# A change to a kernel

A Trainium2 kernel in raw Bass for eight cores. Each change is traced through the code before it is run; then its result is given, and at the end why.

## The inputs

From the reference program:

~~~python
D_MODEL = 1024
BATCH = 8
SEQ = 2048
DEPTH = 1
D_MIX = D_MODEL
N_DN_HEADS = 4
DN_HEAD_DIM = 128
D_DN = N_DN_HEADS * DN_HEAD_DIM
D_SC = D_MIX - D_DN
DN_CONV = 4
SC_CONV = 3
CHUNK = 64
D_FF = 4 * D_MODEL
EPS = 1e-6
D_IN = 4 * D_DN + 2 * N_DN_HEADS + 3 * D_SC
SPLIT_OFFSETS = (3 * D_DN, 4 * D_DN, 4 * D_DN + N_DN_HEADS, 4 * D_DN + 2 * N_DN_HEADS,
                 4 * D_DN + 2 * N_DN_HEADS + D_SC, 4 * D_DN + 2 * N_DN_HEADS + 2 * D_SC)
def setup_inputs(seed: int = 0) -> dict:
    key = jax.random.key(seed)
    ks = jax.random.split(key, 20)
    L, D = DEPTH, D_MODEL
    def nrm(k, shape, scale):
        return jax.random.normal(k, shape, jnp.float32) * scale
    def gain(k, shape):
        return 1.0 + 0.02 * jax.random.normal(k, shape, jnp.float32)
    dt = jnp.exp(jax.random.uniform(ks[9], (L, N_DN_HEADS), jnp.float32,
                                    float(np.log(1e-3)), float(np.log(1e-1))))
    return {
        "x": jax.random.normal(ks[0], (BATCH, SEQ, D), jnp.float32),
        "c": jax.random.normal(ks[1], (BATCH, D), jnp.float32),
        "w_ada": nrm(ks[2], (L, D, 6 * D), 0.5 * D ** -0.5),
        "b_ada": nrm(ks[3], (L, 6 * D), 0.01),
        "pre_mix_norm_w": gain(ks[4], (L, D)),
        "post_mix_norm_w": gain(ks[5], (L, D)),
        "w_in": nrm(ks[6], (L, D, D_IN), D ** -0.5),
        "dn_conv_w": nrm(ks[7], (L, DN_CONV, 3 * D_DN), DN_CONV ** -0.5),
        "dn_a_log": jnp.log(jax.random.uniform(ks[8], (L, N_DN_HEADS), jnp.float32, 1.0, 16.0)),
        "dn_dt_bias": dt + jnp.log(-jnp.expm1(-dt)),
        "dn_norm_w": gain(ks[10], (L, DN_HEAD_DIM)),
        "sc_conv_w": nrm(ks[11], (L, SC_CONV, D_SC), SC_CONV ** -0.5),
        "w_out": nrm(ks[12], (L, D_MIX, D), D_MIX ** -0.5),
        "pre_ffn_norm_w": gain(ks[13], (L, D)),
        "post_ffn_norm_w": gain(ks[14], (L, D)),
        "w_ff1": nrm(ks[15], (L, D, D_FF), D ** -0.5),
        "w_ff2": nrm(ks[16], (L, D_FF, D), D_FF ** -0.5),
    }
~~~

## The kernel

This version passes the check below. Parts that the changes do not touch are left out, as marked.

~~~python
import contextlib
import numpy as np
import ml_dtypes
import concourse.bass as bass
import concourse.mybir as mybir
from concourse.bass_utils import run_bass_kernel_spmd
F32 = mybir.dt.float32
BF16 = mybir.dt.bfloat16
ALU = mybir.AluOpType
AF = mybir.ActivationFunctionType
NCORES = 8
SEQ = 2048
D = 1024
DIN = 3592
NH = 4
DH = 128
DFF = 4096
EPS = 1e-6
NT = SEQ // 128
GT = 4
NGR = NT // GT
GTOK = GT * 128
NEG = -1e9
WIN_C0 = [0, 512, 1024, 1536, 2056, 2568, 3080]
WIN_Q, WIN_Z, WIN_B, WIN_C, WIN_H = 0, 3, 4, 5, 6
GATE_C0 = 2048
TB = 2
NG = NT // TB
NHS = 8
NBLK = NG * 4
NPRE = 4
NACC = 3
DN_STEPS = 25
def v4(ap):
    return ap.rearrange("p (h n) -> p h n", h=4)
def bc_inner(col4):
    return col4.unsqueeze(2).to_broadcast([128, 4, 128])
def bc_mid(m):
    return m.unsqueeze(1).to_broadcast([128, 4, 128])
class Ticks:
    def __init__(self):
        self.parts = [{}, {}, {}]
        self.now = 0
        self.small = set()
    def room(self, lag):
        while any(self.now + lag + d in self.small for d in (-1, 0, 1)):
            lag += 1
        self.small.add(self.now + lag)
        return lag
    def put(self, part, lag, step):
        self.parts[part].setdefault(self.now + lag, []).append(step)
    def listed(self):
        end = max(max(p) for p in self.parts if p) + 1
        return [s for n in range(end) for p in self.parts for s in p.get(n, [])]
def spread(items, a, b):
    return [(a + (b - a) * (i + 0.5) / len(items), it) for i, it in enumerate(items)]
def order_a():
    tk = Ticks()
    def half(kind, idx, part, second):
        tk.put(0, 0, (kind, idx, part, second))
        if not second:
            return
        if kind == "q":
            g, c = idx // 12, idx % 12
            tk.put(1, 0, ("q", idx, 0, 2))
            for j in range(3):
                tk.put(1, 1 + j, ("q", idx, 0, 3 + j))
            tk.put(1, 4, ("q", idx, 0, 6))
            tk.put(1, 5, ("q", idx, 0, 7))
            if c < 8 and c % 2 == 1:
                tk.put(1, 6, ("ssq", g * 4 + c // 2, 0, 0))
                tk.put(1, tk.room(7), ("ssq", g * 4 + c // 2, 0, 1))
            if c == 7:
                for k in range(3):
                    tk.put(1, 10 + k, ("gb", g, 0, k))
                lag = tk.room(13)
                for k in range(3):
                    tk.put(1, lag + k, ("gb", g, 0, 3 + k))
        elif kind == "z":
            tk.put(1, 0, ("z", idx, 0, 2))
            tk.put(1, 0, ("z", idx, 0, 3))
        elif kind == "sc":
            tk.put(1, 0, ("sc", idx, part, 2))
            if part == 1:
                for j in range(3):
                    tk.put(1, 1 + j, ("sc", idx, 1, 3 + j))
        elif kind == "op":
            tk.put(1, 0, ("op", idx, part, 2))
    def ln_group(g, at, gap):
        for p in range(2):
            t0 = g * GT + 2 * p
            base = at + p * 4 * gap
            for a in range(2):
                for k in range(3):
                    tk.put(1, base + a * gap + k, ("ln", t0 + a, 0, k))
            tk.put(1, base + 2 * gap + 2, ("ht", t0 // 2, 0, 0))
            tk.put(0, base + 2 * gap + 3, ("ht", t0 // 2, 0, 1))
    delta = sorted([(t * DN_STEPS / 2.0 + k, t, k) for t in range(NT) for k in range(DN_STEPS)])
    ln_group(0, 0, 3)
    tk.now += 22
    at, ready, cur = 0, [], None
    for r in range(NGR + 1):
        more = r < NGR
        units = []
        if more:
            tk.put(0, 0, ("gates", r, 0, 0))
            tk.small.add(tk.now)
            units += spread([("q", r * 12 + c, 0) for c in range(12)], 0, 0.85)
        if r > 0:
            ss = []
            for i in range(4 * r - 4, 4 * r):
                ss += [("sc", i, 0), ("sc", i, 1), ("z", i, 0), ("sc", i, 2)]
            units += spread(ss, 0, 0.9)
        units = [it for _, it in sorted(units)]
        if r + 1 < NGR:
            ln_group(r + 1, 2, 6 if r > 0 else 3)
        ada = [("ada", j, 0, 0) for j in range(4, 12)] if r == 1 else []
# ... lines 118 to 123 left out
        while units or cur or at < n_dn or ada or side or (ready and not more):
# ... lines 125 to 127 left out
                cur = None
            else:
                late = any(u[0] == "sc" for u in units)
                due = [x for x in ready if x[0] <= tk.now and not (x[1][1] // GT == r - 1 and (late or n < 54))]
                if due and (not units or (n // 2) % 4 == 3):
                    cur = due[0][1]
                    ready.remove(due[0])
                elif units:
                    cur = units.pop(0)
                if cur:
                    half(*cur, 0)
            if ada and n % 4 == 2:
                tk.put(1, tk.room(0), ada.pop(0))
            if side and n >= 6 and not (units and side[0][0][1] > 0):
                for step in side.pop(0):
# ... lines 143 to 173 left out
OA = order_a()
OB = order_b()
RING = {}
# ... lines 177 to 179 left out
RING_USER = {n: key for key, n in RING.items()}
RING_DONE = {}
# ... lines 182 to 185 left out
PRE_USE = {}
# ... lines 187 to 189 left out
PRE_USER = {n: key for key, n in PRE_USE.items()}
ACC_USE = {}
# ... lines 192 to 194 left out
ACC_USER = {n: key for key, n in ACC_USE.items()}
T0_USE = [(_s[0], _s[1]) for _s in OA if (_s[0] == "ht" and _s[3] == 0) or (_s[0] == "dn" and _s[3] == 24) or (_s[0] == "lnb" and _s[3] == 7 and _s[1] % 2 == 0)]
T1_USE = [(_s[0], _s[1]) for _s in OA if (_s[0] == "ht" and _s[3] == 0) or (_s[0] == "dn" and _s[3] == 2) or (_s[0] == "lnb" and _s[3] == 7 and _s[1] % 2 == 0)]
SM_AT = {}
# ... lines 199 to 201 left out
PE_MARKS = ["gr", "tr", "mk", "kk", "qk", "x0"]
# ... lines 203 to 205 left out
ACT_MARKS = ["egr", "DT", "X0"]
# ... lines 207 to 209 left out
DVE_MARKS = ["vk", "qke", "BT", "att", "W0"] + ["Y%d" % _k for _k in range(1, 7)] + ["r", "S", "ov", "on", "onz"]
POOL_MARKS = ["grep", "dg", "pw"]
PE_AT = {m: i + 1 for i, m in enumerate(PE_MARKS)}
ACT_AT = {m: i + 1 for i, m in enumerate(ACT_MARKS)}
DVE_AT = {m: i + 1 for i, m in enumerate(DVE_MARKS)}
POOL_AT = {m: i + 1 for i, m in enumerate(POOL_MARKS)}
PD_FILLS = ["gr", "kk", "qk", "x0"]
# ... lines 217 to 219 left out
PD_FREED = {"gr": ("act", "DT"), "kk": ("dve", "BT"), "qk": ("dve", "att"), "x0": ("act", "X0"),
            "s1": ("dve", "r"), "pr": ("act", "vn"), "o": ("dve", "on"), "s3": ("dve", "S")}
for _k in range(1, 7):
    PD_FREED.update({"y%d" % _k: ("dve", "Y%d" % _k), "x%d" % _k: ("act", "X%d" % _k), "w%d" % _k: ("act", "W%d" % _k)})
PD_NO = {m: i for i, m in enumerate(PD_FILLS)}
FF_AT = [next(s for s in OA if s[0] == "dn" and s[1:] == (15, 0, 0)), [s for s in OA if s[0] == "sc" and s[2:] == (2, 2)][-1]]
def build_program():
    nc = bass.Bass("TRN2", target_bir_lowering=False)
    def din(name, shape, dt=F32):
        return nc.dram_tensor(name, list(shape), dt, kind="ExternalInput").ap()
    x_d = din("x", [SEQ, D])
    ccol_d = din("ccol", [128, 8])
    wada_d = din("w_ada", [D, 6 * D]).rearrange("(kc p) n -> p kc n", p=128)
# ... lines 233 to 238 left out
    win_d = din("w_in", [D, DIN]).rearrange("(kc p) n -> p kc n", p=128)
# ... lines 240 to 250 left out
    out_d = nc.dram_tensor("out", [SEQ, D], F32, kind="ExternalOutput").ap()
    st = contextlib.ExitStack()
    with st:
        TOTAL = 212736
        arena_t = st.enter_context(nc.sbuf_tensor("arena", [128, TOTAL // 2], BF16))
        class Arena:
            def __init__(self, base, size):
                self.base, self.size, self.cur = base, size, 0
            def alloc(self, nbytes, dt=BF16):
                nbytes = (nbytes + 15) // 16 * 16
                assert self.cur + nbytes <= self.size, (self.cur, nbytes, self.size)
                off = self.base + self.cur
                self.cur += nbytes
                ap = arena_t[:, off // 2:(off + nbytes) // 2]
                return ap.bitcast(F32) if dt == F32 else ap
        P_SZ, R1_SZ, R3_SZ, A_SZ = 16 * 1024, 64 * 1024, 34 * 1024, 64 * 1024
        BS_SZ = TOTAL - (P_SZ + R1_SZ + R3_SZ + A_SZ)
        R1_BASE, R3_BASE, A_BASE, BS_BASE = P_SZ, P_SZ + R1_SZ, P_SZ + R1_SZ + R3_SZ, P_SZ + R1_SZ + R3_SZ + A_SZ
        AP_ = Arena(0, P_SZ)
        R1 = arena_t[:, R1_BASE // 2:R3_BASE // 2]
        R3 = arena_t[:, R3_BASE // 2:A_BASE // 2]
        RA = arena_t[:, A_BASE // 2:BS_BASE // 2]
        WIN_BYTES = 8 * DIN * 2
        A1t = Arena(R1_BASE + WIN_BYTES, R1_SZ - WIN_BYTES)
        AA = Arena(A_BASE, A_SZ)
        ABw = Arena(BS_BASE, 16 * 1024)
        ABt = Arena(BS_BASE + 16 * 1024, 12 * 1024)
        ABs = Arena(BS_BASE + 28 * 1024, BS_SZ - 28 * 1024)
        pbanks = [st.enter_context(nc.psum_tensor("pb%d" % i, [128, 512], F32)) for i in range(6)]
        pbanks = [t[:, :] for t in pbanks]
        ptbs = [st.enter_context(nc.psum_tensor("ptb%d" % i, [128, 1024], BF16)) for i in range(2)]
        ptbs = [t[:, :] for t in ptbs]
        PD = [pbanks[2:4], pbanks[4:6]]
# ... lines 284 to 307 left out
        ysq = AP_.alloc(128, F32)
        win_s = [R1[:, i * 4096:(i + 1) * 4096].rearrange("p (k n) -> p k n", k=8) for i in range(7)]
        wgate_s = R1[:, 7 * 4096:7 * 4096 + 64].rearrange("p (k n) -> p k n", k=8)
        wout_s = ABw.alloc(16 * 1024).rearrange("p (k n) -> p k n", k=8)
        bst = Arena(BS_BASE, 2048).alloc(2048, F32)
        wst = [R3[:, i * 4096:(i + 1) * 4096].rearrange("p (k n) -> p k n", k=8) for i in range(4)]
        o17 = R3.rearrange("p (k n) -> p k n", k=8)
        ocatT = o17[:, :, 128:128 + SEQ]
        yT = o17[:, :, 0:SEQ]
        qkvT = [AA.alloc(12 * GTOK * 2).rearrange("p (c n) -> p c n", c=12)]
        hT3 = AA.alloc(8 * GTOK * 2).rearrange("p (k n) -> p k n", k=8)
        hTs = [ocatT[:, :, (g + 1) * GTOK:(g + 2) * GTOK] for g in range(NGR - 1)] + [hT3]
        wst2 = hT3
        PREB = (GTOK + 3) * 4
        PRE = [AA.alloc(PREB, F32) for _ in range(2)]
        ACC = [AA.alloc(GTOK * 4, F32) for _ in range(2)]
        qkvT.append(AA.alloc(12 * GTOK * 2).rearrange("p (c n) -> p c n", c=12))
        Sst = AA.alloc(2048, F32)
        XN = [ABt.alloc(2048) for _ in range(2)]
        xin = ABt.alloc(4096, F32)
# ... lines 328 to 331 left out
        SQ = SQ_r.rearrange("p (c n) -> p c n", c=2)
        gx, ax, ss = A1t.alloc(128, F32), A1t.alloc(128, F32), A1t.alloc(128, F32)
        Lk, GG = A1t.alloc(64, F32), A1t.alloc(128, F32)
        class Group:
            def __init__(self):
                self.gl, self.vks = ABs.alloc(128, F32), ABs.alloc(128, F32)
                self.bd, self.egl, self.qeps = ABs.alloc(64, F32), ABs.alloc(64, F32), ABs.alloc(64, F32)
        GRP = [Group(), Group()]
        halo = ABs.alloc(12 * 3 * 4, F32).rearrange("p (c j) -> p c j", c=12)
        halo2 = ABs.alloc(4 * 2 * 4, F32).rearrange("p (c j) -> p c j", c=4)
        SCOL = [ABs.alloc(16, F32) for _ in range(4)]
# ... lines 343 to 354 left out
                self.kdec, self.vtok = self.vk[:, 0:512], self.vk[:, 512:1024]
                self.Y = ay.alloc(1024)
                self.oc = ABs.alloc(48, F32)
        DNS = [Set(AA, AA), Set(AA, A1t)]
        ff1_s = [R1[:, i * 4096:(i + 1) * 4096].rearrange("p (k n) -> p k n", k=8) for i in range(8)]
        ff2_s = RA.rearrange("p (k n) -> p k n", k=32)
        AB2 = Arena(BS_BASE, 28 * 1024)
        XB = [None, None, AB2.alloc(4096, F32), AB2.alloc(4096, F32)]
        hidT = [AB2.alloc(NHS * TB * 128 * 2).rearrange("p (k n) -> p k n", k=NHS) for _ in range(2)]
        XB[0], XB[1] = AB2.alloc(4096, F32), AB2.alloc(4096, F32)
        RT = [AB2.alloc(2048, F32) for _ in range(2)]
        BCL = [ABs.alloc(16, F32) for _ in range(2)]
        BCE = [ABs.alloc(16, F32) for _ in range(2)]
        XN2 = [SQ_r, ACC[2].bitcast(BF16), early.bitcast(BF16)]
        ETM = [crep_r.bitcast(F32), masks_r.bitcast(F32)]
        def xn2_of(t):
            return XN2[min(t, 2)]
        def sem(name):
            return st.enter_context(nc.semaphore(name))
        const_in = [sem("const_in%d" % i) for i in range(12)]
        ones_set = sem("ones_set")
        cact_act = sem("cact_act")
        cact_dve = sem("cact_dve")
        coef_pool = sem("coef_pool")
        wst_in = [sem("wst_in%d" % i) for i in range(4)]
        wst2_in = sem("wst2_in")
        bst_in = [sem("bst_in%d" % i) for i in range(2)]
        ada_dve = sem("ada_dve")
        win_in = [sem("win_in%d" % i) for i in range(7)]
        gate_in = sem("gate_in")
        wout_in = [sem("wout_in%d" % i) for i in range(2)]
        wout_rdy = sem("wout_rdy")
        ring_pe = sem("ring_pe")
        sm_act = sem("sm_act")
        xin_in = sem("xin_in")
        ln_act = sem("ln_act")
        ln_pool = sem("ln_pool")
        ht_pe = sem("ht_pe")
# ... lines 393 to 433 left out
        ADA_POS = {0: 1, 1: 0, 3: 3, 4: 2}
        ADA_INC = {0: 1, 1: 2, 2: 2, 3: 1, 4: 2, 5: 2}
        ada_after = np.cumsum([ADA_INC[j // 2] for j in range(12)]).tolist()
        BST_USE = {j: i for i, j in enumerate([4, 5, 10, 11])}
        GBP, GBA = 11, 6
        def ring_done(kind, idx, part):
            return RING_DONE[(kind, idx, part)]
        def ring_bank(kind, idx, part):
            return pbanks[RING[(kind, idx, part)] % 2]
        def pre_of(kind, idx):
            return PRE[PRE_USE[(kind, idx)] % NPRE]
        def acc_of(kind, idx):
            return ACC[ACC_USE[(kind, idx)] % NACC]
        def mark(sems, table, size, t, m):
            return sems[t % 2], t // 2 * size + table[m]
        def pe_mark(t, m):
            return mark(d_pe, PE_AT, len(PE_MARKS), t, m)
        def act_mark(t, m):
            return mark(d_act, ACT_AT, len(ACT_MARKS), t, m)
        def dve_mark(t, m):
            return mark(d_dve, DVE_AT, len(DVE_MARKS), t, m)
        def pool_mark(t, m):
            return mark(d_pool, POOL_AT, len(POOL_MARKS), t, m)
        def set_bank(t, m):
            return PD[t % 2][(t // 2 * len(PD_FILLS) + PD_NO[m]) % 2]
        def heads():
            return [slice(h * 128, (h + 1) * 128) for h in range(NH)]
        def pre_free(eng, kind, idx):
            n = PRE_USE[(kind, idx)]
            if n < NPRE:
                return
            was, j = PRE_USER[n - NPRE]
            if was == "q":
                eng.wait_ge(qk_dve, j + 1)
                eng.wait_ge(halo_saved, j + 1)
            elif was == "z":
                eng.wait_ge(zg_dve, j + 1)
            else:
                eng.wait_ge(sc_conv1, j + 1)
                eng.wait_ge(halo2_saved, j + 1)
        def acc_free(eng, kind, idx):
            n = ACC_USE[(kind, idx)]
            if n < NACC:
                return
            was, j = ACC_USER[n - NACC]
            if was == "q":
                eng.wait_ge(qk_dve, j + 1)
            else:
                eng.wait_ge(sc_dve, j + 1)
        def old_group(eng, g, m):
            if g >= 2:
                for t in (4 * (g - 2) + 2, 4 * (g - 2) + 3):
                    eng.wait_ge(*dve_mark(t, m))
        def pe_program(pe):
            def fill(kind, idx, part):
# ... lines 489 to 497 left out
                elif was == "sc":
                    pe.wait_ge((sc_act, sc_ch, sc_dve)[at], j + 1)
                elif was == "op":
                    pe.wait_ge(yo_dve, 2 * j + at + 1)
                elif was == "ada":
                    pe.wait_ge(ada_dve, ada_after[j])
                else:
                    pe.wait_ge(sm_act, SM_AT[(was, j)])
                return pbanks[n % 2]
            def ada(j, ps):
                stg = wst[j] if j < 4 else wst2
                if j < 4:
                    pe.wait_ge(wst_in[j], 16)
                else:
                    pe.wait_ge(wst2_in, 16 * (j - 3))
                if j // 2 in (2, 5):
                    for kc in range(8):
                        i = pe.matmul(ps, lhsT=crep[:, kc, :], rhs=stg[:, kc, :], start=(kc == 0), stop=(kc == 7))
                else:
                    for fb in range(4):
                        for kc in range(8):
                            i = pe.matmul(ps[:, fb:fb + 1], lhsT=stg[:, kc, fb * 128:(fb + 1) * 128], rhs=cactb[:, kc:kc + 1],
                                          start=(kc == 0), stop=(kc == 7))
                i.then_inc(ring_pe, 1)
            def t_free(uses, n, act_side):
                if n == 0:
                    return
                was, j = uses[n - 1]
                if was == "ht":
                    pe.wait_ge(hT_act if act_side else hT_dve, 4 * (j + 1))
                elif was == "dn":
                    pe.wait_ge(*(act_mark(j, "oc") if act_side else dve_mark(j, "vk")))
                else:
                    pe.wait_ge(h2_act if act_side else h2_dve, 4)
            def lnb(t):
                pe.wait_ge(lb_act, 2 * t + 2)
                if t >= 2:
                    pe.wait_ge(h2_act, 4 * (t // 2))
                    pe.wait_ge(h2_dve, 4 * (t // 2))
                elif t == 0:
                    t_free(T0_USE, T0_USE.index(("lnb", 0)), True)
                    t_free(T1_USE, T1_USE.index(("lnb", 0)), False)
                for kc in range(8):
                    at = (kc % 4) * 256 + t % 2 * 128
                    i = pe.transpose(ptbs[kc // 4][:, at:at + 128], xn2_of(t)[:, kc * 128:(kc + 1) * 128], ident)
                i.then_inc(lb_pe, 1)
            pe.wait_ge(cact_dve, 13)
            pe.wait_ge(const_in[0], 16)
            for j in range(4):
                if j >= 2:
                    pe.wait_ge(ada_dve, ada_after[j - 2])
                ada(j, pbanks[j % 2])
            for kind, idx, part, step in OA:
                if kind == "ht" and step == 0:
                    pe.wait_ge(ln_act, 4 * idx + 4)
                    t_free(T0_USE, T0_USE.index(("ht", idx)), True)
                    t_free(T1_USE, T1_USE.index(("ht", idx)), False)
                    for a in range(2):
# ... lines 556 to 621 left out
                    def bank(m):
                        n = t // 2 * len(PD_FILLS) + PD_NO[m]
                        if n >= 2:
                            r0, was = divmod(n - 2, len(PD_FILLS))
                            eng, at = PD_FREED[PD_FILLS[was]]
                            pe.wait_ge(*(act_mark if eng == "act" else dve_mark)(2 * r0 + t % 2, at))
                        elif t < 2:
                            pe.wait_ge(ada_dve, ada_after[3])
                        return set_bank(t, m)
# ... lines 631 to 762 left out
        def act_program(act):
# ... lines 764 to 767 left out
            def lnb(t, k):
                xb, xn2 = XB[t % 4], xn2_of(t)
                bc = BCL[t % 2]
                if k == 4:
                    act.wait_ge(lb_dve, 5 * t + 5)
                    act.activation(out=xn2, in_=xb, func=AF.Square, accum_out=bc[:, 2:3]).then_inc(lb_act, 1)
                elif k == 6:
                    act.wait_ge(lb_pool, 4 * t + 4)
                    act.activation(out=xn2, in_=xb, func=AF.Identity, scale=bc[:, 3:4]).then_inc(lb_act, 1)
            def h2(g):
                act.wait_ge(lb_pe, TB * (g + 1))
                for kc in range(4):
                    act.activation(out=yT[:, kc, g * 256:(g + 1) * 256], in_=ptbs[0][:, kc * 256:(kc + 1) * 256], func=AF.Identity,
                                   bias=modc[:, 3, kc:kc + 1], scale=modc[:, 2, kc:kc + 1]).then_inc(h2_act, 1)
            for kind, idx, part, step in OA:
                if kind == "ln":
                    sc, xn = SCOL[idx % 4], XN[idx % 2]
                    if step == 0:
                        act.wait_ge(xin_in, 16 * (idx + 1))
                        if idx >= 2:
                            act.wait_ge(ht_pe, idx // 2)
                        act.activation(out=xn, in_=xin, func=AF.Square, accum_out=sc[:, 0:1]).then_inc(ln_act, 1)
                    elif step == 2:
                        act.wait_ge(ln_pool, 2 * idx + 2)
                        act.activation(out=xn, in_=xin, func=AF.Identity, scale=sc[:, 1:2]).then_inc(ln_act, 1)
                elif kind == "ht" and step == 1:
                    g = idx // 2
                    act.wait_ge(ht_pe, idx + 1)
# ... lines 796 to 827 left out
                elif kind == "gb":
                    G = GRP[idx % 2]
# ... lines 830 to 929 left out
        def dve_program(dve):
# ... lines 931 to 947 left out
            def ada(j, ps):
                vec, half = j // 2, j % 2
                had = ada_after[j] - ADA_INC[vec]
                dve.wait_ge(ring_pe, j + 1 if j < 4 else ring_done("ada", j, 0))
                if vec in (2, 5):
                    Gs = (Gm if vec == 2 else Gf)[:, half * 512:(half + 1) * 512]
                    u = BST_USE[j]
                    dve.wait_ge(bst_in[0], 16 * (u + 1))
                    dve.wait_ge(bst_in[1], 16 * (u + 1))
                    dve.tensor_tensor(out=Gs, in0=ps, in1=Gs, op=ALU.add).then_inc(ada_dve, 1)
                    dve.wait_ge(ada_dve, had + 1)
                    dve.tensor_tensor(out=Gs, in0=Gs, in1=bst, op=ALU.mult).then_inc(ada_dve, 1)
                else:
                    ci = ADA_POS[vec]
                    if j == 0:
                        for i in (9, 10, 11):
                            dve.wait_ge(const_in[i], 16)
                    dst = modc[:, ci, half * 4:(half + 1) * 4]
                    dve.tensor_tensor(out=dst, in0=ps[:, 0:4], in1=badac[:, vec, half * 4:(half + 1) * 4], op=ALU.add).then_inc(ada_dve, 1)
                    if vec in (1, 4):
                        wn = wnc[:, 0 if vec == 1 else 1, half * 4:(half + 1) * 4]
                        dve.wait_ge(ada_dve, had + 1)
                        dve.scalar_tensor_tensor(out=dst, in0=dst, scalar=1.0, in1=wn, op0=ALU.add, op1=ALU.mult).then_inc(ada_dve, 1)
# ... lines 971 to 994 left out
            def h2(g):
                dve.wait_ge(lb_pe, TB * (g + 1))
                for kc in range(4, 8):
                    dve.tensor_scalar(out=yT[:, kc, g * 256:(g + 1) * 256], in0=ptbs[1][:, (kc - 4) * 256:(kc - 3) * 256],
                                      scalar1=modc[:, 2, kc:kc + 1], scalar2=modc[:, 3, kc:kc + 1], op0=ALU.mult, op1=ALU.add).then_inc(h2_dve, 1)
            for j in range(4):
                ada(j, pbanks[j % 2])
            for kind, idx, part, step in OA:
# ... lines 1003 to 1044 left out
                elif kind == "sc" and step >= 2:
# ... lines 1046 to 1051 left out
                            dve.tensor_tensor(out=pre[:, 3:3 + GTOK], in0=ring_bank("sc", idx, 1), in1=pre[:, 3:3 + GTOK], op=ALU.mult).then_inc(sc_ch, 1)
# ... lines 1053 to 1061 left out
                    elif part == 2:
                        dve.wait_ge(ring_pe, ring_done(kind, idx, part))
                        dve.wait_ge(sc_conv1, idx + 1)
                        dve.tensor_tensor(out=ocatT[:, 4 + c, g * GTOK:(g + 1) * GTOK], in0=ring_bank("sc", idx, 2), in1=acc_of("sc", idx), op=ALU.mult).then_inc(sc_dve, 1)
                elif kind == "op":
                    if step == 0 and idx == 0 and part == 0:
                        for i in range(2):
                            dve.wait_ge(wout_in[i], 16)
                            dve.wait_ge(const_in[3], 16)
                            dve.tensor_scalar(out=wout_s[:, 0:4, i * 512:(i + 1) * 512], in0=wout_s[:, 0:4, i * 512:(i + 1) * 512], scalar1=nwc, scalar2=0.5, op0=ALU.mult, op1=ALU.mult).then_inc(wout_rdy, 1)
                    elif step == 2:
                        u = 2 * idx + part
                        dve.wait_ge(yo_act, u + 1)
                        dve.tensor_copy(out=yT[:, part * 4:(part + 1) * 4, idx * 128:(idx + 1) * 128], in_=v4(ring_bank("op", idx, part))).then_inc(yo_dve, 1)
# ... lines 1076 to 1102 left out
                        dve.tensor_tensor(out=B.att, in0=set_bank(t, "qk"), in1=B.DT, op=ALU.mult).then_inc(inc, 1)
# ... lines 1104 to 1165 left out
                            dve.wait_ge(ep_dve, 5 * t + 2 + nh)
                            dve.tensor_tensor(out=xb[:, hs], in0=xb[:, hs], in1=ETM[nh], op=ALU.add).then_inc(ep_dve, 1)
        def pool_program(pool):
            pool.memset(nhalf, -0.5).then_inc(coef_pool, 1)
            pool.memset(sgn8[:, 0:4], 1.0).then_inc(coef_pool, 1)
            pool.memset(sgn8[:, 4:8], -1.0).then_inc(coef_pool, 1)
            pool.memset(bias8[:, 4:8], 0.0).then_inc(coef_pool, 1)
            pool.memset(coef8[:, 4:8], -1.0).then_inc(coef_pool, 1)
            pool.memset(halo, 0.0).then_inc(halo_set, 1)
            pool.memset(halo2, 0.0).then_inc(halo_set, 1)
            pool.memset(Sst, 0.0).then_inc(s_set, 1)
            pool.memset(Sbf, 0.0).then_inc(s_set, 1)
            for j in range(4):
                pool.dma_start(out=wst[j], in_=wada_d[:, :, j * 512:(j + 1) * 512]).then_inc(wst_in[j], 16)
            pool.dma_start(out=wgate_s, in_=win_d[:, :, GATE_C0:GATE_C0 + 8]).then_inc(gate_in, 16)
            for i in (0, 1, 2, WIN_Z, WIN_C, WIN_H, WIN_B):
                pool.dma_start(out=win_s[i], in_=win_d[:, :, WIN_C0[i]:WIN_C0[i] + 512]).then_inc(win_in[i], 16)
            pool.dma_start(out=wst2, in_=wada_d[:, :, 4 * 512:5 * 512]).then_inc(wst2_in, 16)
            pool.wait_ge(const_in[4], 16)
            pool.tensor_copy(out=bias8[:, 0:4], in_=dtb).then_inc(coef_pool, 1)
            pool.wait_ge(cact_dve, 1)
            pool.tensor_copy(out=coef8[:, 0:4], in_=negA).then_inc(coef_pool, 1)
            pool.wait_ge(coef_pool, 7)
            pool.wait_ge(halo_set, 2)
            def root(out, in_, scale, shift, done, before):
                pool.tensor_scalar(out=out, in0=in_, scalar1=scale, scalar2=shift, op0=ALU.mult, op1=ALU.add).then_inc(done, 1)
                pool.wait_ge(done, before + 1)
                pool.tensor_tensor(out=out, in0=out, in1=nhalf[:, 0:1], op=ALU.pow).then_inc(done, 1)
            def lnb(t, k):
                bc = BCL[t % 2]
                if k == 1:
                    pool.wait_ge(lb_dve, 5 * t + 1)
                    root(bc[:, 1:2], bc[:, 0:1], 1.0 / D, EPS, lb_pool, 4 * t)
                elif k == 5:
                    pool.wait_ge(lb_act, 2 * t + 1)
                    root(bc[:, 3:4], bc[:, 2:3], 1.0 / D, EPS, lb_pool, 4 * t + 2)
            def load_ff1(i):
                pool.dma_start(out=ff1_s[i], in_=wff1_d[:, :, i * 512:(i + 1) * 512]).then_inc(ff1_in[i], 16)
            def load_ff2(i):
                pool.dma_start(out=ff2_s[:, i * 4:(i + 1) * 4, :], in_=wff2_d[:, i * 4:(i + 1) * 4, :]).then_inc(ff2_in[i], 16)
            for kind, idx, part, step in OA:
# ... lines 1207 to 1225 left out
                    pool.tensor_copy(out=pre_of("sc", idx)[:, 1:3], in_=halo2[:, c, :]).then_inc(pre2_head, 1)
# ... lines 1227 to 1229 left out
                    pool.tensor_copy(out=halo2[:, idx % 4, :], in_=pre_of("sc", idx)[:, GTOK + 1:GTOK + 3]).then_inc(halo2_saved, 1)
                elif kind == "gb":
                    G = GRP[idx % 2]
# ... lines 1233 to 1265 left out
                        pool.wait_ge(gb_pool, g0 + 10)
                        pool.tensor_tensor(out=Lk, in0=G.bd, in1=GG[:, 16:32], op=ALU.add).then_inc(gb_pool, 1)
                elif kind == "ada":
                    if idx < 11:
                        pool.wait_ge(ring_pe, ring_done("ada", idx, 0))
                        pool.dma_start(out=wst2, in_=wada_d[:, :, (idx + 1) * 512:(idx + 2) * 512]).then_inc(wst2_in, 16)
                    else:
                        pool.wait_ge(ada_dve, ada_after[11])
                        for i in range(2):
                            pool.dma_start(out=wout_s[:, :, i * 512:(i + 1) * 512], in_=wout_d[:, :, i * 512:(i + 1) * 512]).then_inc(wout_in[i], 16)
                elif kind == "lnb":
                    lnb(idx, step)
                elif kind == "dn":
                    t, g = idx, idx // GT
                    B, G, inc = DNS[t % 2], GRP[g % 2], d_pool[t % 2]
                    if step == 0:
                        pool.wait_ge(gb_pool, GBP * g + 7)
                        if t >= 2:
                            pool.wait_ge(*pe_mark(t - 2, "s3"))
                        pool.tensor_copy(out=v4(B.grep), in_=bc_inner(G.gl[:, t % GT * 8:t % GT * 8 + 4])).then_inc(inc, 1)
                    elif step == 4:
                        pool.wait_ge(*dve_mark(t, "BT"))
                        pool.affine_select(out=v4(B.BT), in_=v4(B.BT), pattern=[[0, 4], [1, 128]], compare_op=ALU.not_equal, fill=-1.0, base=0, channel_multiplier=-1).then_inc(inc, 1)
                    elif step == 22:
                        pool.wait_ge(*dve_mark(t, "ov"))
                        pool.tensor_tensor(out=B.oc[:, 8:12], in0=B.oc[:, 4:8], in1=nhalf, op=ALU.pow).then_inc(inc, 1)
                if (kind, idx, part, step) == FF_AT[0]:
                    pool.wait_ge(ring_pe, ring_done("q", 12 * NGR - 1, 0))
                    for i in range(3):
                        load_ff1(i)
                elif (kind, idx, part, step) == FF_AT[1]:
                    pool.wait_ge(sc_dve, 4 * NGR)
                    pool.wait_ge(zg_dve, NT)
                    pool.wait_ge(halo2_saved, 4 * NGR)
                    for t in range(NT - 8, NT - 4):
                        pool.wait_ge(*pe_mark(t, "qk"))
                        pool.wait_ge(*dve_mark(t, "qke"))
                    for i in (3, 4, 5, 6):
                        load_ff1(i)
                    for i in range(3):
                        load_ff2(i)
            for t in (NT - 2, NT - 1):
                pool.wait_ge(*dve_mark(t, "onz"))
                pool.wait_ge(*act_mark(t, "oc"))
            pool.wait_ge(lb_pe, TB)
            load_ff1(7)
            for i in range(3, 8):
                load_ff2(i)
            for kind, i0, i1, i2 in OB:
                if kind == "lnb":
# ... lines 1316 to 1321 left out
        def sp_program(sp):
            loads = [(ident, identb_d), (tri, tri_d), (masks, masks_d), (nwc, nw_d), (dtb, dtb_d.partition_broadcast(128)),
                     (alog, alog_d.partition_broadcast(128)), (ccol, ccol_d), (cwt, cw_d), (scwt, scw_d), (badac, badac_d), (wnc[:, 0, :], wprec_d), (wnc[:, 1, :], wpreffnc_d)]
            for i, (dst, src) in enumerate(loads):
                sp.dma_start(out=dst, in_=src).then_inc(const_in[i], 16)
            def load_b(j):
                vec, half = j // 2, j % 2
                cols = slice(half * 512, (half + 1) * 512)
                sp.dma_start(out=(Gm if vec == 2 else Gf)[:, cols], in_=bada_d[j * 512:(j + 1) * 512].partition_broadcast(128)).then_inc(bst_in[0], 16)
                sp.dma_start(out=bst, in_=(wpost_d if vec == 2 else wpostffn_d)[cols].partition_broadcast(128)).then_inc(bst_in[1], 16)
            for kind, idx, part, step in OA:
                if kind == "ln" and step == 0:
                    if idx >= 1:
                        sp.wait_ge(ln_act, 2 * idx)
                    sp.dma_start(out=xin, in_=x_d[idx * 128:(idx + 1) * 128, :]).then_inc(xin_in, 16)
                    if idx == 3:
                        load_b(4)
                elif kind == "ada" and idx in (4, 5, 10):
                    sp.wait_ge(ada_dve, ada_after[idx])
                    load_b({4: 5, 5: 10, 10: 11}[idx])
            sp.wait_ge(ln_act, 2 * NT)
            sp.wait_ge(ht_pe, NT // 2)
            for t in range(4):
                if t == 2:
                    sp.wait_ge(ring_pe, ring_done("op", NT - 1, 1))
                sp.dma_start(out=XB[t], in_=x_d[t * 128:(t + 1) * 128, :]).then_inc(xb_in[t], 16)
            for t in range(NT):
                sp.wait_ge(ep_dve, 5 * (t + 1))
                sp.dma_start(out=out_d[t * 128:(t + 1) * 128, :], in_=XB[t % 4]).then_inc(out_done[t % 4], 16)
                if t + 4 < NT:
                    sp.wait_ge(out_done[t % 4], 16 * (t // 4 + 1))
                    sp.dma_start(out=XB[t % 4], in_=x_d[(t + 4) * 128:(t + 5) * 128, :]).then_inc(xb_in[t % 4], 16)
            for i in range(4):
                sp.wait_ge(out_done[i], 16 * (NT // 4))
# ... lines 1356 to 1399 left out
def kernel(**inputs):
    nc = build_program()
    in_maps = make_in_maps(**inputs)
    res = run_bass_kernel_spmd(nc, in_maps, core_ids=list(range(NCORES)))
    return np.stack([np.asarray(r["out"], dtype=np.float32) for r in res.results], axis=0)
~~~

## The check

Each version is built for the chip and then run in the instruction-level simulator with its race detector on. The run must end, and the outputs must be finite and agree with the reference within bounds. A version can fail by a data race, a semaphore race, a deadlock, NaN or inf, wrong values, a read of memory that it has not written, or a refusal by the build. The simulator fills memory that was never written with NaN and refuses most reads of bytes that still belong to an earlier tile.

## Change 1, to the kernel above

~~~diff
--- before.py
+++ after.py
@@ -86,6 +86,7 @@
                     tk.put(1, 1 + j, ("sc", idx, 1, 3 + j))
         elif kind == "op":
             tk.put(1, 0, ("op", idx, part, 2))
+            tk.put(1, 1, ("op", idx, part, 3))
     def ln_group(g, at, gap):
         for p in range(2):
             t0 = g * GT + 2 * p
@@ -95,7 +96,9 @@
                     tk.put(1, base + a * gap + k, ("ln", t0 + a, 0, k))
             tk.put(1, base + 2 * gap + 2, ("ht", t0 // 2, 0, 0))
             tk.put(0, base + 2 * gap + 3, ("ht", t0 // 2, 0, 1))
-    delta = sorted([(t * DN_STEPS / 2.0 + k, t, k) for t in range(NT) for k in range(DN_STEPS)])
+    def place(t):
+        return t * DN_STEPS / 2.0 if t < NT - GT else (t - t % 2) * DN_STEPS / 2.0 + t % 2 * 7
+    delta = sorted([(place(t) + k, t, k) for t in range(NT) for k in range(DN_STEPS)])
     ln_group(0, 0, 3)
     tk.now += 22
     at, ready, cur = 0, [], None
@@ -110,6 +113,8 @@
             ss = []
             for i in range(4 * r - 4, 4 * r):
                 ss += [("sc", i, 0), ("sc", i, 1), ("z", i, 0), ("sc", i, 2)]
+            if not more:
+                ss.sort(key=lambda u: u[0] == "sc")
             units += spread(ss, 0, 0.9)
         units = [it for _, it in sorted(units)]
         if r + 1 < NGR:
@@ -128,7 +133,7 @@
                 cur = None
             else:
                 late = any(u[0] == "sc" for u in units)
-                due = [x for x in ready if x[0] <= tk.now and not (x[1][1] // GT == r - 1 and (late or n < 54))]
+                due = [x for x in ready if x[0] <= tk.now and not (x[1][1] // GT == r - 1 and (late or r == 1))]
                 if due and (not units or (n // 2) % 4 == 3):
                     cur = due[0][1]
                     ready.remove(due[0])
@@ -136,7 +141,7 @@
                     cur = units.pop(0)
                 if cur:
                     half(*cur, 0)
-            if ada and n % 4 == 2:
+            if ada and n % 7 == 4:
                 tk.put(1, tk.room(0), ada.pop(0))
             if side and n >= 6 and not (units and side[0][0][1] > 0):
                 for step in side.pop(0):
@@ -222,7 +227,7 @@
 for _k in range(1, 7):
     PD_FREED.update({"y%d" % _k: ("dve", "Y%d" % _k), "x%d" % _k: ("act", "X%d" % _k), "w%d" % _k: ("act", "W%d" % _k)})
 PD_NO = {m: i for i, m in enumerate(PD_FILLS)}
-FF_AT = [next(s for s in OA if s[0] == "dn" and s[1:] == (15, 0, 0)), [s for s in OA if s[0] == "sc" and s[2:] == (2, 2)][-1]]
+FF_AT = [("z", NT - GT, 0, 2), ("sc", NT - GT, 0, 2), [s for s in OA if s[0] == "sc" and s[2:] == (2, 2)][-1], ("dn", NT - 1, 0, 8)]
 def build_program():
     nc = bass.Bass("TRN2", target_bir_lowering=False)
     def din(name, shape, dt=F32):
@@ -308,7 +313,8 @@
         ysq = AP_.alloc(128, F32)
         win_s = [R1[:, i * 4096:(i + 1) * 4096].rearrange("p (k n) -> p k n", k=8) for i in range(7)]
         wgate_s = R1[:, 7 * 4096:7 * 4096 + 64].rearrange("p (k n) -> p k n", k=8)
-        wout_s = ABw.alloc(16 * 1024).rearrange("p (k n) -> p k n", k=8)
+        wout_r = ABw.alloc(16 * 1024)
+        wout_s = wout_r.rearrange("p (k n) -> p k n", k=8)
         bst = Arena(BS_BASE, 2048).alloc(2048, F32)
         wst = [R3[:, i * 4096:(i + 1) * 4096].rearrange("p (k n) -> p k n", k=8) for i in range(4)]
         o17 = R3.rearrange("p (k n) -> p k n", k=8)
@@ -317,11 +323,13 @@
         qkvT = [AA.alloc(12 * GTOK * 2).rearrange("p (c n) -> p c n", c=12)]
         hT3 = AA.alloc(8 * GTOK * 2).rearrange("p (k n) -> p k n", k=8)
         hTs = [ocatT[:, :, (g + 1) * GTOK:(g + 2) * GTOK] for g in range(NGR - 1)] + [hT3]
-        wst2 = hT3
+        wst2 = [hT3, wout_r[:, 4096:8192].rearrange("p (k n) -> p k n", k=8)]
+        xin2 = wout_r[:, 2048:4096].bitcast(F32)
         PREB = (GTOK + 3) * 4
         PRE = [AA.alloc(PREB, F32) for _ in range(2)]
         ACC = [AA.alloc(GTOK * 4, F32) for _ in range(2)]
-        qkvT.append(AA.alloc(12 * GTOK * 2).rearrange("p (c n) -> p c n", c=12))
+        late_r = AA.alloc(12 * GTOK * 2)
+        qkvT.append(late_r.rearrange("p (c n) -> p c n", c=12))
         Sst = AA.alloc(2048, F32)
         XN = [ABt.alloc(2048) for _ in range(2)]
         xin = ABt.alloc(4096, F32)
@@ -355,7 +363,13 @@
                 self.kdec, self.vtok = self.vk[:, 0:512], self.vk[:, 512:1024]
                 self.Y = ay.alloc(1024)
                 self.oc = ABs.alloc(48, F32)
+        set_base = A_BASE + AA.cur
         DNS = [Set(AA, AA), Set(AA, A1t)]
+        XE = [late_r[:, i * 2048:(i + 1) * 2048].bitcast(F32) for i in range(3)]
+        XE += [Arena(set_base + i * 4096, 4096).alloc(4096, F32) for i in range(5)]
+        assert set_base + 5 * 4096 <= A_BASE + AA.cur
+        def x_of(t):
+            return XE[t] if t < 8 else xin2 if t in (9, 11) else xin
         ff1_s = [R1[:, i * 4096:(i + 1) * 4096].rearrange("p (k n) -> p k n", k=8) for i in range(8)]
         ff2_s = RA.rearrange("p (k n) -> p k n", k=32)
         AB2 = Arena(BS_BASE, 28 * 1024)
@@ -377,7 +391,7 @@
         cact_dve = sem("cact_dve")
         coef_pool = sem("coef_pool")
         wst_in = [sem("wst_in%d" % i) for i in range(4)]
-        wst2_in = sem("wst2_in")
+        wst2_in = [sem("wst2_in%d" % i) for i in range(2)]
         bst_in = [sem("bst_in%d" % i) for i in range(2)]
         ada_dve = sem("ada_dve")
         win_in = [sem("win_in%d" % i) for i in range(7)]
@@ -386,7 +400,8 @@
         wout_rdy = sem("wout_rdy")
         ring_pe = sem("ring_pe")
         sm_act = sem("sm_act")
-        xin_in = sem("xin_in")
+        xe_in = [sem("xe_in%d" % i) for i in range(4)]
+        xin_in = [sem("xin_in%d" % i) for i in range(2)]
         ln_act = sem("ln_act")
         ln_pool = sem("ln_pool")
         ht_pe = sem("ht_pe")
@@ -456,6 +471,13 @@
             return mark(d_pool, POOL_AT, len(POOL_MARKS), t, m)
         def set_bank(t, m):
             return PD[t % 2][(t // 2 * len(PD_FILLS) + PD_NO[m]) % 2]
+        def x_landed(eng, t):
+            if t < 8:
+                eng.wait_ge(xe_in[t // 2], 32)
+            elif t in (9, 11):
+                eng.wait_ge(xin_in[1], 16 * (t // 2 - 3))
+            else:
+                eng.wait_ge(xin_in[0], 16 * (t // 2 - 3 if t < 12 else t - 9))
         def heads():
             return [slice(h * 128, (h + 1) * 128) for h in range(NH)]
         def pre_free(eng, kind, idx):
@@ -505,11 +527,11 @@
                     pe.wait_ge(sm_act, SM_AT[(was, j)])
                 return pbanks[n % 2]
             def ada(j, ps):
-                stg = wst[j] if j < 4 else wst2
+                stg = wst[j] if j < 4 else wst2[j % 2]
                 if j < 4:
                     pe.wait_ge(wst_in[j], 16)
                 else:
-                    pe.wait_ge(wst2_in, 16 * (j - 3))
+                    pe.wait_ge(wst2_in[j % 2], 16 * (j // 2 - 1))
                 if j // 2 in (2, 5):
                     for kc in range(8):
                         i = pe.matmul(ps, lhsT=crep[:, kc, :], rhs=stg[:, kc, :], start=(kc == 0), stop=(kc == 7))
@@ -542,13 +564,14 @@
                     i = pe.transpose(ptbs[kc // 4][:, at:at + 128], xn2_of(t)[:, kc * 128:(kc + 1) * 128], ident)
                 i.then_inc(lb_pe, 1)
             pe.wait_ge(cact_dve, 13)
-            pe.wait_ge(const_in[0], 16)
             for j in range(4):
                 if j >= 2:
                     pe.wait_ge(ada_dve, ada_after[j - 2])
                 ada(j, pbanks[j % 2])
             for kind, idx, part, step in OA:
                 if kind == "ht" and step == 0:
+                    if idx == 0:
+                        pe.wait_ge(const_in[0], 16)
                     pe.wait_ge(ln_act, 4 * idx + 4)
                     t_free(T0_USE, T0_USE.index(("ht", idx)), True)
                     t_free(T1_USE, T1_USE.index(("ht", idx)), False)
@@ -783,13 +806,13 @@
                 if kind == "ln":
                     sc, xn = SCOL[idx % 4], XN[idx % 2]
                     if step == 0:
-                        act.wait_ge(xin_in, 16 * (idx + 1))
+                        x_landed(act, idx)
                         if idx >= 2:
                             act.wait_ge(ht_pe, idx // 2)
-                        act.activation(out=xn, in_=xin, func=AF.Square, accum_out=sc[:, 0:1]).then_inc(ln_act, 1)
+                        act.activation(out=xn, in_=x_of(idx), func=AF.Square, accum_out=sc[:, 0:1]).then_inc(ln_act, 1)
                     elif step == 2:
                         act.wait_ge(ln_pool, 2 * idx + 2)
-                        act.activation(out=xn, in_=xin, func=AF.Identity, scale=sc[:, 1:2]).then_inc(ln_act, 1)
+                        act.activation(out=xn, in_=x_of(idx), func=AF.Identity, scale=sc[:, 1:2]).then_inc(ln_act, 1)
                 elif kind == "ht" and step == 1:
                     g = idx // 2
                     act.wait_ge(ht_pe, idx + 1)
@@ -1069,7 +1092,7 @@
                             dve.wait_ge(wout_in[i], 16)
                             dve.wait_ge(const_in[3], 16)
                             dve.tensor_scalar(out=wout_s[:, 0:4, i * 512:(i + 1) * 512], in0=wout_s[:, 0:4, i * 512:(i + 1) * 512], scalar1=nwc, scalar2=0.5, op0=ALU.mult, op1=ALU.mult).then_inc(wout_rdy, 1)
-                    elif step == 2:
+                    elif step == 3:
                         u = 2 * idx + part
                         dve.wait_ge(yo_act, u + 1)
                         dve.tensor_copy(out=yT[:, part * 4:(part + 1) * 4, idx * 128:(idx + 1) * 128], in_=v4(ring_bank("op", idx, part))).then_inc(yo_dve, 1)
@@ -1166,6 +1189,13 @@
                             dve.wait_ge(ep_dve, 5 * t + 2 + nh)
                             dve.tensor_tensor(out=xb[:, hs], in0=xb[:, hs], in1=ETM[nh], op=ALU.add).then_inc(ep_dve, 1)
         def pool_program(pool):
+            for j in range(4):
+                pool.dma_start(out=wst[j], in_=wada_d[:, :, j * 512:(j + 1) * 512]).then_inc(wst_in[j], 16)
+            pool.dma_start(out=wgate_s, in_=win_d[:, :, GATE_C0:GATE_C0 + 8]).then_inc(gate_in, 16)
+            for i in (0, 1, 2, WIN_Z, WIN_C, WIN_H, WIN_B):
+                pool.dma_start(out=win_s[i], in_=win_d[:, :, WIN_C0[i]:WIN_C0[i] + 512]).then_inc(win_in[i], 16)
+            for j in (4, 5):
+                pool.dma_start(out=wst2[j % 2], in_=wada_d[:, :, j * 512:(j + 1) * 512]).then_inc(wst2_in[j % 2], 16)
             pool.memset(nhalf, -0.5).then_inc(coef_pool, 1)
             pool.memset(sgn8[:, 0:4], 1.0).then_inc(coef_pool, 1)
             pool.memset(sgn8[:, 4:8], -1.0).then_inc(coef_pool, 1)
@@ -1175,12 +1205,6 @@
             pool.memset(halo2, 0.0).then_inc(halo_set, 1)
             pool.memset(Sst, 0.0).then_inc(s_set, 1)
             pool.memset(Sbf, 0.0).then_inc(s_set, 1)
-            for j in range(4):
-                pool.dma_start(out=wst[j], in_=wada_d[:, :, j * 512:(j + 1) * 512]).then_inc(wst_in[j], 16)
-            pool.dma_start(out=wgate_s, in_=win_d[:, :, GATE_C0:GATE_C0 + 8]).then_inc(gate_in, 16)
-            for i in (0, 1, 2, WIN_Z, WIN_C, WIN_H, WIN_B):
-                pool.dma_start(out=win_s[i], in_=win_d[:, :, WIN_C0[i]:WIN_C0[i] + 512]).then_inc(win_in[i], 16)
-            pool.dma_start(out=wst2, in_=wada_d[:, :, 4 * 512:5 * 512]).then_inc(wst2_in, 16)
             pool.wait_ge(const_in[4], 16)
             pool.tensor_copy(out=bias8[:, 0:4], in_=dtb).then_inc(coef_pool, 1)
             pool.wait_ge(cact_dve, 1)
@@ -1266,11 +1290,12 @@
                         pool.wait_ge(gb_pool, g0 + 10)
                         pool.tensor_tensor(out=Lk, in0=G.bd, in1=GG[:, 16:32], op=ALU.add).then_inc(gb_pool, 1)
                 elif kind == "ada":
-                    if idx < 11:
+                    if idx < 10:
                         pool.wait_ge(ring_pe, ring_done("ada", idx, 0))
-                        pool.dma_start(out=wst2, in_=wada_d[:, :, (idx + 1) * 512:(idx + 2) * 512]).then_inc(wst2_in, 16)
-                    else:
+                        pool.dma_start(out=wst2[idx % 2], in_=wada_d[:, :, (idx + 2) * 512:(idx + 3) * 512]).then_inc(wst2_in[idx % 2], 16)
+                    elif idx == 11:
                         pool.wait_ge(ada_dve, ada_after[11])
+                        pool.wait_ge(ln_act, 2 * 12)
                         for i in range(2):
                             pool.dma_start(out=wout_s[:, :, i * 512:(i + 1) * 512], in_=wout_d[:, :, i * 512:(i + 1) * 512]).then_inc(wout_in[i], 16)
                 elif kind == "lnb":
@@ -1282,6 +1307,8 @@
                         pool.wait_ge(gb_pool, GBP * g + 7)
                         if t >= 2:
                             pool.wait_ge(*pe_mark(t - 2, "s3"))
+                        else:
+                            pool.wait_ge(ln_act, 2 * 8)
                         pool.tensor_copy(out=v4(B.grep), in_=bc_inner(G.gl[:, t % GT * 8:t % GT * 8 + 4])).then_inc(inc, 1)
                     elif step == 4:
                         pool.wait_ge(*dve_mark(t, "BT"))
@@ -1294,22 +1321,32 @@
                     for i in range(3):
                         load_ff1(i)
                 elif (kind, idx, part, step) == FF_AT[1]:
+                    pool.wait_ge(ring_pe, ring_done("z", NT - 1, 0))
+                    for t in range(NT - 8, NT - 4):
+                        pool.wait_ge(*pe_mark(t, "qk"))
+                        pool.wait_ge(*dve_mark(t, "qke"))
+                    load_ff1(3)
+                    load_ff2(0)
+                elif (kind, idx, part, step) == FF_AT[2]:
                     pool.wait_ge(sc_dve, 4 * NGR)
                     pool.wait_ge(zg_dve, NT)
                     pool.wait_ge(halo2_saved, 4 * NGR)
-                    for t in range(NT - 8, NT - 4):
+                    load_ff2(1)
+                    load_ff1(4)
+                    load_ff1(5)
+                    load_ff2(2)
+                    load_ff1(6)
+                elif (kind, idx, part, step) == FF_AT[3]:
+                    for t in range(NT - 4, NT):
                         pool.wait_ge(*pe_mark(t, "qk"))
                         pool.wait_ge(*dve_mark(t, "qke"))
-                    for i in (3, 4, 5, 6):
-                        load_ff1(i)
-                    for i in range(3):
-                        load_ff2(i)
+                    load_ff2(3)
             for t in (NT - 2, NT - 1):
                 pool.wait_ge(*dve_mark(t, "onz"))
                 pool.wait_ge(*act_mark(t, "oc"))
             pool.wait_ge(lb_pe, TB)
             load_ff1(7)
-            for i in range(3, 8):
+            for i in range(4, 8):
                 load_ff2(i)
             for kind, i0, i1, i2 in OB:
                 if kind == "lnb":
@@ -1322,8 +1359,18 @@
         def sp_program(sp):
             loads = [(ident, identb_d), (tri, tri_d), (masks, masks_d), (nwc, nw_d), (dtb, dtb_d.partition_broadcast(128)),
                      (alog, alog_d.partition_broadcast(128)), (ccol, ccol_d), (cwt, cw_d), (scwt, scw_d), (badac, badac_d), (wnc[:, 0, :], wprec_d), (wnc[:, 1, :], wpreffnc_d)]
-            for i, (dst, src) in enumerate(loads):
-                sp.dma_start(out=dst, in_=src).then_inc(const_in[i], 16)
+            def load_x(t, signal):
+                sp.dma_start(out=x_of(t), in_=x_d[t * 128:(t + 1) * 128, :]).then_inc(signal, 16)
+            for i in (6, 5, 9, 10, 11, 0):
+                sp.dma_start(out=loads[i][0], in_=loads[i][1]).then_inc(const_in[i], 16)
+            for t in range(4):
+                load_x(t, xe_in[t // 2])
+            for i in (7, 4, 1, 3, 8, 2):
+                sp.dma_start(out=loads[i][0], in_=loads[i][1]).then_inc(const_in[i], 16)
+            for t in range(4, 8):
+                load_x(t, xe_in[t // 2])
+            load_x(8, xin_in[0])
+            load_x(9, xin_in[1])
             def load_b(j):
                 vec, half = j // 2, j % 2
                 cols = slice(half * 512, (half + 1) * 512)
@@ -1331,11 +1378,11 @@
                 sp.dma_start(out=bst, in_=(wpost_d if vec == 2 else wpostffn_d)[cols].partition_broadcast(128)).then_inc(bst_in[1], 16)
             for kind, idx, part, step in OA:
                 if kind == "ln" and step == 0:
-                    if idx >= 1:
-                        sp.wait_ge(ln_act, 2 * idx)
-                    sp.dma_start(out=xin, in_=x_d[idx * 128:(idx + 1) * 128, :]).then_inc(xin_in, 16)
                     if idx == 3:
                         load_b(4)
+                    if idx >= 10:
+                        sp.wait_ge(ln_act, 2 * (idx if idx >= 13 else idx - 1))
+                        load_x(idx, xin_in[1 if idx == 11 else 0])
                 elif kind == "ada" and idx in (4, 5, 10):
                     sp.wait_ge(ada_dve, ada_after[idx])
                     load_b({4: 5, 5: 10, 10: 11}[idx])
~~~

### Trace

1. The diff, in order.
- order_a: each `op` gets a step 3 one tick after step 2. `place(t)` moves the delta steps of tiles 12..15. Round 4 sorts `z` before `sc`. The `due` test changes, and `ada` goes to `n % 7 == 4`.
- FF_AT: four markers instead of two.
- `wst2` becomes two buffers, hT3 and the upper half of wout. `xin2` is wout bytes 4096..8191.
- `XE` holds tiles 0..7 in `late_r` and the set area. `x_of` and `x_landed` go with it.
- Semaphores: `wst2_in[2]`, `xe_in[4]`, `xin_in[2]`.
- PE: the ident wait moves to the first `ht`. ACT reads `x_of`. DVE copies `op` at step 3.
- Pool: weight DMAs come first, `ada` loads run two ahead, wout waits on `ln_act`, dn 0 and 1 wait on `ln_act`, and the FF loads are split.
- SP: constants are reordered, x loads run early, and the tile 10..15 loads are gated.

2. Tile counts. `xe_in[t//2]` receives two DMAs and is waited at 32, the full sum, so no partial fill can pass it. `xin_in[0]` serves 8, 10, 12, 13, 14, 15. Its waits are 16, 32, then 16*(t-9) = 48, 64, 80, 96. `xin_in[1]` serves 9 and 11 at 16 and 32. The Trainium skill says that two DMAs in flight on one semaphore can fill an intermediate count. Here load 10 starts only at `ln_act` 18, after tile 8 was consumed, so increments that belong to different waits do not overlap.

3. Reuse of xin and xin2. Load 10 waits 18 (tiles 0..8 finished, xin free). Load 11 waits 20 (tile 9 finished, xin2 free). Load 12 waits 22 (tile 10 finished). Load 13 waits 26, load 14 waits 28, load 15 waits 30. Each count matches the previous holder. ACT issues `ln` in tile order because gap is at least 3, so the counts mean what the waits assume.

4. Overlap inside wout. `bst` is bytes 0..2047, xin2 is 4096..8191, wst2[1] is 8192..16383. These are disjoint. The wout load covers all of them. It waits `ada_after[11]`, hence bst and wst2 are consumed, and `ln_act` 24, hence tile 11 is consumed. Could Pool block there on an `ln` listed later? In round 1 `ln_group(2, 2, 6)` puts tile 11's last step at offset 26+6+2 = 34. If n advances one per tick, the eighth `ada` starts near n = 53, later in the list. The increments of n and tk.now are left out, but the spacing leaves a wide margin.

5. wst2. Even j 4, 6, 8, 10 and odd j 5, 7, 9, 11 wait 16*(j//2-1) = 16, 32, 48, 64. Pool at `ada` idx loads idx+2 into the same parity after `ring_done("ada", idx, 0)`, so PE has read the buffer. Index 10 loads nothing and 9 loads 11. The chain closes.

6. XE. `late_r` holds 6144 elements, exactly three tiles of 2048. It becomes qkvT[1]; its first writer follows group 1's q matmuls, which follow the transposes of tiles 4..7 and so the reads of tiles 0..2. The five others need 20480 bytes from `set_base`. The printed AA allocations reach 12288+8192+4128+4096+12288+2048 = 43040, leaving 22496; an assert guards the rest, and the set sizes are in the left-out `__init__`. Set writers start with grep, where `pool.wait_ge(ln_act, 2 * 8)` covers tiles 0..7. Later engines in that tile depend on PE marks behind grep. Tile 7's `ln` is in round 0 near offset 19, ahead of dn 0, so Pool does not wait on its own later root.

7. Startup. The first four `ada` calls use crep, cactb and staged weights, no ident. The ident wait stands before the first transpose. Pool's DMAs now precede the memsets and touch other buffers. Constants keep their semaphore indices; 6, 5, 9, 10, 11, 0, 7, 4, 1, 3, 8, 2 are all twelve.

8. FF loads. ff1[0..2] wait for q 47, listed before z 12. At sc 12, all z fills have been listed because of the round-4 sort, so `ring_done("z", 15, 0)` is reachable. ff1[3] covers only the z weights. ff2[0] is RA bytes 0..8191, part of qkvT[0]; the qk and qke waits of tiles 8..11 cover it. ff2[1] and ff2[2] reach hT3 and PRE and sit behind the sc, zg and halo waits. ff2[3] is 24576..32767: the PRE tail, ACC[0], ACC[1] and the start of qkvT[1]. Its printed waits cover qkvT[1] only. The PRE and ACC protection comes from FF_AT[2] having run earlier on Pool. Is dn 15 step 8 after the last sc? It sits at key 190 of at most 206, and sc units end at 0.9 of their spread; the pacing is left out, so the order is probable, not proven.

9. place. Tiles 12, 13, 14, 15 start at keys 150, 157, 175, 182. Tile 12 ends at 174 before 14, and 13 ends at 181 before 15. Tile 11, however, starts at 137.5 and ends at 161.5, while tile 13 of the same set starts at 157. Could a cycle form? Pool at dn 13 step 0 waits `pe_mark(11, "s3")`, and PE's gr of 13 waits for the bank freed two fills earlier, possibly `on` of tile 11. The listing runs 13/0, 11/20, 13/1, 11/21, 13/2, 11/22, 13/3, 11/23, 13/4. If s3 were issued by PE after the gr of 13, or `on` by DVE after its vk of 13, the engines would block. The steps of s3, gr, on and vk are in left-out lines, so the cycle cannot be shown. Buffers remain guarded by the same waits, so the outcome there is pass or stall, not corruption.

10. State between tiles. Tile 13 runs 7 keys behind tile 12, so its state read must follow tile 12's S by step number. `pw` at step 22 follows `ov`, and the recurrence sits late in the 25 steps. A span under 7 fits, though the exact steps are left out.

11. op step 3. ACT remains at step 2 and DVE moves one tick later; `yo_act` is still waited and `yo_dve` still counts in order. PE's fill waits `2 * j + at + 1`, so the ring bank stays protected.

12. Forecast. All printed counts, overlaps and reuse waits close. The first remaining risk is a deadlock from tile 13 overlapping tile 11; the second is a race of ff2[3] on ACC. The riskiest new access is the x loads into the delta sets, closed by `pool.wait_ge(ln_act, 2 * 8)`. No fault follows from printed lines, so a pass is forecast, with the overlap lowering confidence.

Verdict before the run: it passes the check (chance of passing: 62 in 100).

### Result

The version deadlocked.

~~~text
DeadlockException: Deadlock detected!
simulate(): machine quiescent with 5 timeline(s) still parked — deadlock:
  Core 0: PE waits for PL, PL waits for PE.
  Core 0: PE is stuck at I-4031 (EventSemaphore, just before kernel.py:658): d_pool1 (Sem182) is 17 and must be >= 19. PL I-13909 (TensorCopy, kernel.py:1312) would add 1, but comes 1 instruction after I-13908, where PL is stuck; 6 more instructions would add to it.
  Core 0: PL is stuck at I-13908 (EventSemaphore, just before kernel.py:1312): d_pe1 (Sem176) is 165 and must be >= 167. PE I-4036 (Matmult, kernel.py:658) would add 1, but comes 5 instructions after I-4031, where PE is stuck; 58 more instructions would add to it.
  Core 0: ACT is stuck at I-9974 (EventSemaphore, just before kernel.py:901): d_pe1 (Sem176) is 165 and must be >= 169. PE I-4036 (Matmult, kernel.py:658) would add 1, but comes 5 instructions after I-4031, where PE is stuck; 58 more instructions would add to it.
  Core 0: DVE is stuck at I-12164 (EventSemaphore, just before kernel.py:1150): d_pe1 (Sem176) is 165 and must be >= 167. PE I-4036 (Matmult, kernel.py:658) would add 1, but comes 5 instructions after I-4031, where PE is stuck; 58 more instructions would add to it.
  Core 0: SP is stuck at I-14239 (EventSemaphore, just before kernel.py:1394): ring_pe (Sem136) is 153 and must be >= 180. PE I-4076 (Matmult, kernel.py:608) would add 1, but comes 45 instructions after I-4031, where PE is stuck; 26 more instructions would add to it.
~~~

## Trying a fix

Step 9 names it: Pool's tile 13 `grep` waits `pe_mark(11, "s3")` (`d_pe1` 165, needs 167), while PE waits for that `grep` (`d_pool1` 17, needs 19). Same-set tiles need starts 25 keys apart; `place` leaves 19.5. Repairing 13 alone collides with 15, so uniform spacing returns.

~~~diff
--- before.py
+++ after.py
@@ -97,7 +97,5 @@
             tk.put(1, base + 2 * gap + 2, ("ht", t0 // 2, 0, 0))
             tk.put(0, base + 2 * gap + 3, ("ht", t0 // 2, 0, 1))
-    def place(t):
-        return t * DN_STEPS / 2.0 if t < NT - GT else (t - t % 2) * DN_STEPS / 2.0 + t % 2 * 7
-    delta = sorted([(place(t) + k, t, k) for t in range(NT) for k in range(DN_STEPS)])
+    delta = sorted([(t * DN_STEPS / 2.0 + k, t, k) for t in range(NT) for k in range(DN_STEPS)])
     ln_group(0, 0, 3)
     tk.now += 22
~~~

Tile 11 ends at key 161.5 and tile 13 starts at 162.5; tile 13 ends at 186.5 and tile 15 starts at 187.5. No set is reopened early, and marks stay in count order. The other changes stay. What remains is what the stall hid: the round 4 order, the reachability of the last three `FF_AT` markers, and `ff2[3]` against `ACC`, which rests on pacing lines that are left out. Chance of passing: 73 in 100.

The patched version passed the check.

The run confirms the cure: with `t * DN_STEPS / 2.0` back, same-set tiles no longer overlap in the listing; the patched version was not run on a chip. It gives up the 5.5-key advance of tiles 13 and 15 and keeps the rest of the change. "Same-set tiles need starts 25 keys apart" is too strict: with steps 0 to 24, 24 keys suffice, since `sorted` puts the lower tile first in a tie.

## Why change 1 failed

The rule comes from the code. `mark` returns `sems[t % 2], t // 2 * size + table[m]`, so tiles of one parity share cumulative counters, and on each counter all marks of the earlier tile must precede those of the next. Before the change, `t * DN_STEPS / 2.0` ensured this: same-set tiles started 25 keys apart, one key after the last step of the tile before.

A chip would likely hang too (not run): these are ordinary semaphore waits, and the Trainium skill lists unsatisfiable waits as a cause of kernel hangs.

The trace in hindsight. Step 9 found the place. It computed the overlap and the right interleaving, quoted the `s3` wait of tile 13, then closed with "the cycle cannot be shown" and "Buffers remain guarded by the same waits". It never ran `mark` for the pair. Printed Pool lines suffice to show broken counting: `grep` of 13 (key 157) precedes `pw` of 11 (key 159.5), so the 18th increment is the `grep` while `pool_mark(13, "grep")` asks for 19. A count can then be met by the wrong tile, so "not corruption" was unfounded as well. Step 9 looked at PE's bank wait and left out the wait on `grep`.

Step 12's second risk, `load_ff2(3)` over ACC, was out of reach of the failing run, since Pool stopped ahead of the marker `("dn", NT - 1, 0, 8)`. The patched version ran past that marker and passed, so no race showed there in its order. Step 12's "All printed counts, overlaps and reuse waits close" and "No fault follows from printed lines" are false for the same pair of Pool marks.

Two slips are harmless. Step 1 says that `place(t)` moves tiles 12..15, but 12 and 14 keep 150 and 175; only 13 and 15 move. In step 7, for j 0 to 3, `j // 2` is 0 or 1, so those `ada` calls read `cactb` and the staged weights but not `crep`. The sums in steps 2, 6 and 8 recount correctly.

To carry over. When a schedule change moves tiles that share a cumulative semaphore, check that the last step of the earlier tile still sorts before the first step of the next one on the same counter. Then recompute one wait value by hand across any overlap.
